# Rescheduling the differential-attention stage: lambda and gain constants computed earlier in the mixer, statistics and normalisation spread over the projection groups, and score, transpose, value and output steps replaced by an explicit placement table

A Trainium2 kernel in Tile, reviewed for correctness before it was run.

## The reference

~~~python
import jax, jax.numpy as jnp
from jax import lax
import numpy as np
D_MODEL = 1024
BATCH = 1
SEQ = 256
DEPTH = 1
CHUNK = 64
SG_BLOCK = 128
A_WIDTH = 1024
A_GROUPS = 8
A_GROUP_DIM = A_WIDTH // A_GROUPS
B_WIDTH = 1024
B_GROUPS = 8
CONV_WIDTH = 3
D_FF = 4 * D_MODEL
N_BRANCHES = 2
EPS = 1e-6
IN_COLS = 2 * A_WIDTH + 3 * B_WIDTH + N_BRANCHES * D_MODEL
def rmsnorm(x, g):
    xf = x.astype(jnp.float32)
    y = xf * lax.rsqrt(jnp.mean(xf * xf, axis=-1, keepdims=True) + EPS)
    return (y * g.astype(jnp.float32)).astype(x.dtype)
def chunk_mask():
    c = jnp.arange(SG_BLOCK) // CHUNK
    return c[None, :] <= c[:, None]
def spatial_gating(u, v, w_s, b_s):
    bsz, s, _ = v.shape
    vb = v.reshape(bsz, s // SG_BLOCK, SG_BLOCK, A_GROUPS, A_GROUP_DIM)
    w = jnp.where(chunk_mask()[None], w_s, jnp.zeros_like(w_s))
    mixed = jnp.einsum('gij,bnjgc->bnigc', w, vb) + b_s.T[None, None, :, :, None]
    return u * mixed.reshape(bsz, s, A_WIDTH)
def causal_dwconv(z, w):
    s = z.shape[1]
    zp = jnp.pad(z, ((0, 0), (CONV_WIDTH - 1, 0), (0, 0)))
    y = w[0] * zp[:, 0:s]
    for k in range(1, CONV_WIDTH):
        y = y + w[k] * zp[:, k:k + s]
    return y
def first_inputs(seed: int = 0) -> dict:
    key = jax.random.key(seed)
    ks = jax.random.split(key, 16)
    f32 = jnp.float32
    nrm = lambda k, shape, scale: jax.random.normal(k, shape, f32) * scale
    return {
        "x": nrm(ks[0], (BATCH, SEQ, D_MODEL), 1.0),
        "norm_mix_g": 1.0 + nrm(ks[1], (DEPTH, D_MODEL), 0.1),
        "w_in": nrm(ks[2], (DEPTH, D_MODEL, IN_COLS), D_MODEL ** -0.5),
        "b_gate": nrm(ks[3], (DEPTH, N_BRANCHES * D_MODEL), 0.01),
        "norm_v_g": 1.0 + nrm(ks[4], (DEPTH, A_WIDTH), 0.1),
        "w_s": nrm(ks[5], (DEPTH, A_GROUPS, SG_BLOCK, SG_BLOCK), SG_BLOCK ** -0.5),
        "b_s": 1.0 + nrm(ks[6], (DEPTH, A_GROUPS, SG_BLOCK), 0.1),
        "conv_w": nrm(ks[7], (DEPTH, CONV_WIDTH, B_WIDTH), CONV_WIDTH ** -0.5),
        "w_proj_a": nrm(ks[8], (DEPTH, A_WIDTH, D_MODEL), A_WIDTH ** -0.5),
        "w_proj_b": nrm(ks[9], (DEPTH, B_WIDTH, D_MODEL), B_WIDTH ** -0.5),
        "w_out": nrm(ks[10], (DEPTH, D_MODEL, D_MODEL), D_MODEL ** -0.5),
        "norm_ff_g": 1.0 + nrm(ks[11], (DEPTH, D_MODEL), 0.1),
        "w_ff1": nrm(ks[12], (DEPTH, D_MODEL, D_FF), D_MODEL ** -0.5),
        "w_ff2": nrm(ks[13], (DEPTH, D_FF, D_MODEL), D_FF ** -0.5),
        "norm_final_g": 1.0 + nrm(ks[14], (D_MODEL,), 0.1),
    }
def first_block(x, norm_mix_g, w_in, b_gate, norm_v_g, w_s, b_s, conv_w, w_proj_a, w_proj_b,
              w_out, norm_ff_g, w_ff1, w_ff2, norm_final_g):
    split_at = [A_WIDTH, 2 * A_WIDTH, 2 * A_WIDTH + B_WIDTH, 2 * A_WIDTH + 2 * B_WIDTH,
                2 * A_WIDTH + 3 * B_WIDTH, 2 * A_WIDTH + 3 * B_WIDTH + D_MODEL]
    for l in range(DEPTH):
        h = rmsnorm(x, norm_mix_g[l])
        proj = jnp.einsum('bsd,dc->bsc', h, w_in[l])
        u, v, bg, cg, xs, ga, gb = jnp.split(proj, split_at, axis=-1)
        ga = ga + b_gate[l, :D_MODEL]
        gb = gb + b_gate[l, D_MODEL:]
        u = jax.nn.gelu(u, approximate=False)
        v = rmsnorm(jax.nn.gelu(v, approximate=False), norm_v_g[l])
        a = spatial_gating(u, v, w_s[l], b_s[l])
        c = bg * causal_dwconv(cg * xs, conv_w[l])
        m = (jax.nn.sigmoid(ga) * jnp.einsum('bsc,cd->bsd', a, w_proj_a[l])
             + jax.nn.sigmoid(gb) * jnp.einsum('bsc,cd->bsd', c, w_proj_b[l]))
        x = x + jnp.einsum('bsd,de->bse', m, w_out[l])
        hf = rmsnorm(x, norm_ff_g[l])
        z = jax.nn.relu(jnp.einsum('bsd,df->bsf', hf, w_ff1[l]))
        x = x + jnp.einsum('bsf,fd->bsd', z * z, w_ff2[l])
    return rmsnorm(x, norm_final_g)
DEPTH_2 = 2
Q_BLOCK = 128
ROPE_THETA = 500000.0
NORM_EPS = 1e-6
N_MIXERS = 2
DA_HEADS = 8
DA_HEAD_DIM = D_MODEL // (2 * DA_HEADS)
DA_ROT = DA_HEAD_DIM // 4
MLA_HEADS = 16
MLA_Q_RANK = 384
MLA_KV_RANK = 256
MLA_NOPE = 64
MLA_ROPE = 32
MLA_V = 64
FFN_HIDDEN = 2816
N_DA_LAYERS = (DEPTH_2 + N_MIXERS - 1) // N_MIXERS
N_MLA_LAYERS = DEPTH_2 // N_MIXERS
def rms_norm(x, g):
    xf = x.astype(jnp.float32)
    y = xf * lax.rsqrt(jnp.mean(xf * xf, axis=-1, keepdims=True) + NORM_EPS)
    return (y * g.astype(jnp.float32)).astype(x.dtype)
def rope_tables(seq_len, rot_dim):
    inv = ROPE_THETA ** (-jnp.arange(0, rot_dim, 2, dtype=jnp.float32) / rot_dim)
    ang = jnp.arange(seq_len, dtype=jnp.float32)[:, None] * inv[None, :]
    return jnp.cos(ang), jnp.sin(ang)
def apply_rope(x, cos, sin):
    shape = (x.shape[1],) + (1,) * (x.ndim - 3) + (cos.shape[-1],)
    c = cos.reshape(shape).astype(x.dtype)
    s = sin.reshape(shape).astype(x.dtype)
    x1, x2 = jnp.split(x, 2, axis=-1)
    return jnp.concatenate([x1 * c - x2 * s, x2 * c + x1 * s], axis=-1)
def chunk_mask_2(blk, seq_len):
    q_pos = blk * Q_BLOCK + jnp.arange(Q_BLOCK)
    k_pos = jnp.arange(seq_len)
    return (k_pos[None, :] // CHUNK) <= (q_pos[:, None] // CHUNK)
def to_blocks(t):
    b, s = t.shape[0], t.shape[1]
    return jnp.moveaxis(t.reshape((b, s // Q_BLOCK, Q_BLOCK) + t.shape[2:]), 1, 0)
def from_blocks(t):
    t = jnp.moveaxis(t, 0, 1)
    return t.reshape((t.shape[0], t.shape[1] * t.shape[2]) + t.shape[3:])
def masked_softmax(s, mask):
    s = jnp.where(mask, s, jnp.finfo(jnp.float32).min)
    return jax.nn.softmax(s, axis=-1)
def diff_attention(h, w_qkv, lq1, lk1, lq2, lk2, subln_g, w_o, lambda_init, cos, sin):
    b, s, _ = h.shape
    qkv = h @ w_qkv
    q, k, v = jnp.split(qkv, 3, axis=-1)
    q = q.reshape(b, s, DA_HEADS, 2, DA_HEAD_DIM)
    k = k.reshape(b, s, DA_HEADS, 2, DA_HEAD_DIM)
    v = v.reshape(b, s, DA_HEADS, 2 * DA_HEAD_DIM)
    q = jnp.concatenate([apply_rope(q[..., :DA_ROT], cos, sin), q[..., DA_ROT:]], axis=-1)
    k = jnp.concatenate([apply_rope(k[..., :DA_ROT], cos, sin), k[..., DA_ROT:]], axis=-1)
    lam = (jnp.exp(jnp.sum(lq1.astype(jnp.float32) * lk1.astype(jnp.float32)))
           - jnp.exp(jnp.sum(lq2.astype(jnp.float32) * lk2.astype(jnp.float32)))
           + lambda_init)
    scale = DA_HEAD_DIM ** -0.5
    def block(args):
        qb, blk = args
        sc = jnp.einsum('bqhcd,bkhcd->bhcqk', qb, k).astype(jnp.float32) * scale
        p = masked_softmax(sc, chunk_mask_2(blk, s)[None, None, None])
        a = p[:, :, 0] - lam * p[:, :, 1]
        return jnp.einsum('bhqk,bkhe->bqhe', a.astype(v.dtype), v)
    nb = s // Q_BLOCK
    o = from_blocks(lax.map(block, (to_blocks(q), jnp.arange(nb))))
    o = rms_norm(o, subln_g) * (1.0 - lambda_init)
    return o.reshape(b, s, D_MODEL) @ w_o
def mla_attention(h, w_in, q_norm_g, kv_norm_g, w_uq, w_ukv, w_o, cos, sin):
    b, s, _ = h.shape
    proj = h @ w_in
    c_q = rms_norm(proj[..., :MLA_Q_RANK], q_norm_g)
    c_kv = rms_norm(proj[..., MLA_Q_RANK:MLA_Q_RANK + MLA_KV_RANK], kv_norm_g)
    k_pe = apply_rope(proj[..., MLA_Q_RANK + MLA_KV_RANK:], cos, sin)
    q = (c_q @ w_uq).reshape(b, s, MLA_HEADS, MLA_NOPE + MLA_ROPE)
    q_nope = q[..., :MLA_NOPE]
    q_pe = apply_rope(q[..., MLA_NOPE:], cos, sin)
    kv = (c_kv @ w_ukv).reshape(b, s, MLA_HEADS, MLA_NOPE + MLA_V)
    k_nope = kv[..., :MLA_NOPE]
    v = kv[..., MLA_NOPE:]
    scale = (MLA_NOPE + MLA_ROPE) ** -0.5
    def block(args):
        qn, qp, blk = args
        sc = (jnp.einsum('bqhd,bkhd->bhqk', qn, k_nope)
              + jnp.einsum('bqhr,bkr->bhqk', qp, k_pe)).astype(jnp.float32) * scale
        p = masked_softmax(sc, chunk_mask_2(blk, s)[None, None])
        return jnp.einsum('bhqk,bkhe->bqhe', p.astype(v.dtype), v)
    nb = s // Q_BLOCK
    o = from_blocks(lax.map(block, (to_blocks(q_nope), to_blocks(q_pe), jnp.arange(nb))))
    return o.reshape(b, s, MLA_HEADS * MLA_V) @ w_o
def conv_ffn(h, w_up, conv_w, conv_b, w_down):
    u = h @ w_up
    c = lax.conv_general_dilated(
        u, conv_w[:, None, :].astype(u.dtype), window_strides=(1,),
        padding=[(CONV_WIDTH - 1, 0)], dimension_numbers=('NWC', 'WIO', 'NWC'),
        feature_group_count=u.shape[-1]) + conv_b
    g, val = jnp.split(c, 2, axis=-1)
    return (jax.nn.silu(g) * val) @ w_down
def second_inputs(seed: int = 0) -> dict:
    key = jax.random.key(seed)
    ks = jax.random.split(key, 24)
    f32 = jnp.float32
    def nrm(k, shape, scale):
        return jax.random.normal(k, shape, f32) * scale
    def gain(k, shape):
        return 1.0 + 0.01 * jax.random.normal(k, shape, f32)
    mla_in = MLA_Q_RANK + MLA_KV_RANK + MLA_ROPE
    return {
        "x": jax.random.normal(ks[0], (BATCH, SEQ, D_MODEL), f32),
        "attn_norm_g": gain(ks[1], (DEPTH_2, D_MODEL)),
        "ffn_norm_g": gain(ks[2], (DEPTH_2, D_MODEL)),
        "da_w_qkv": nrm(ks[3], (N_DA_LAYERS, D_MODEL, 3 * D_MODEL), D_MODEL ** -0.5),
        "da_lam_q1": nrm(ks[4], (N_DA_LAYERS, DA_HEAD_DIM), 0.1),
        "da_lam_k1": nrm(ks[5], (N_DA_LAYERS, DA_HEAD_DIM), 0.1),
        "da_lam_q2": nrm(ks[6], (N_DA_LAYERS, DA_HEAD_DIM), 0.1),
        "da_lam_k2": nrm(ks[7], (N_DA_LAYERS, DA_HEAD_DIM), 0.1),
        "da_subln_g": gain(ks[8], (N_DA_LAYERS, 2 * DA_HEAD_DIM)),
        "da_w_o": nrm(ks[9], (N_DA_LAYERS, D_MODEL, D_MODEL), D_MODEL ** -0.5),
        "mla_w_in": nrm(ks[10], (N_MLA_LAYERS, D_MODEL, mla_in), D_MODEL ** -0.5),
        "mla_q_norm_g": gain(ks[11], (N_MLA_LAYERS, MLA_Q_RANK)),
        "mla_kv_norm_g": gain(ks[12], (N_MLA_LAYERS, MLA_KV_RANK)),
        "mla_w_uq": nrm(ks[13], (N_MLA_LAYERS, MLA_Q_RANK, MLA_HEADS * (MLA_NOPE + MLA_ROPE)), MLA_Q_RANK ** -0.5),
        "mla_w_ukv": nrm(ks[14], (N_MLA_LAYERS, MLA_KV_RANK, MLA_HEADS * (MLA_NOPE + MLA_V)), MLA_KV_RANK ** -0.5),
        "mla_w_o": nrm(ks[15], (N_MLA_LAYERS, MLA_HEADS * MLA_V, D_MODEL), (MLA_HEADS * MLA_V) ** -0.5),
        "ffn_w_up": nrm(ks[16], (DEPTH_2, D_MODEL, 2 * FFN_HIDDEN), D_MODEL ** -0.5),
        "ffn_conv_w": nrm(ks[17], (DEPTH_2, CONV_WIDTH, 2 * FFN_HIDDEN), CONV_WIDTH ** -0.5),
        "ffn_conv_b": nrm(ks[18], (DEPTH_2, 2 * FFN_HIDDEN), 0.01),
        "ffn_w_down": nrm(ks[19], (DEPTH_2, FFN_HIDDEN, D_MODEL), FFN_HIDDEN ** -0.5),
        "final_norm_g": gain(ks[20], (D_MODEL,)),
    }
def second_block(x, attn_norm_g, ffn_norm_g, da_w_qkv, da_lam_q1, da_lam_k1, da_lam_q2, da_lam_k2,
              da_subln_g, da_w_o, mla_w_in, mla_q_norm_g, mla_kv_norm_g, mla_w_uq, mla_w_ukv,
              mla_w_o, ffn_w_up, ffn_conv_w, ffn_conv_b, ffn_w_down, final_norm_g):
    s = x.shape[1]
    cos_da, sin_da = rope_tables(s, DA_ROT)
    cos_mla, sin_mla = rope_tables(s, MLA_ROPE)
    for i in range(DEPTH_2):
        h = rms_norm(x, attn_norm_g[i])
        j = i // N_MIXERS
        if i % N_MIXERS == 0:
            lambda_init = 0.8 - 0.6 * float(np.exp(-0.3 * i))
            x = x + diff_attention(h, da_w_qkv[j], da_lam_q1[j], da_lam_k1[j], da_lam_q2[j],
                                   da_lam_k2[j], da_subln_g[j], da_w_o[j], lambda_init,
                                   cos_da, sin_da)
        else:
            x = x + mla_attention(h, mla_w_in[j], mla_q_norm_g[j], mla_kv_norm_g[j],
                                  mla_w_uq[j], mla_w_ukv[j], mla_w_o[j], cos_mla, sin_mla)
        h = rms_norm(x, ffn_norm_g[i])
        x = x + conv_ffn(h, ffn_w_up[i], ffn_conv_w[i], ffn_conv_b[i], ffn_w_down[i])
    return rms_norm(x, final_norm_g)
def setup_inputs(seed=0):
    out = dict(first_inputs(seed))
    for name, value in second_inputs(seed + 1).items():
        if name != "x":
            out[name + "_2"] = value
    return out
def reference(
    x, norm_mix_g, w_in, b_gate, norm_v_g, w_s, b_s, conv_w, w_proj_a, w_proj_b, w_out,
    norm_ff_g, w_ff1, w_ff2, norm_final_g, attn_norm_g_2, ffn_norm_g_2, da_w_qkv_2, da_lam_q1_2,
    da_lam_k1_2, da_lam_q2_2, da_lam_k2_2, da_subln_g_2, da_w_o_2, mla_w_in_2, mla_q_norm_g_2,
    mla_kv_norm_g_2, mla_w_uq_2, mla_w_ukv_2, mla_w_o_2, ffn_w_up_2, ffn_conv_w_2, ffn_conv_b_2,
    ffn_w_down_2, final_norm_g_2,
):
    x = first_block(
        x, norm_mix_g, w_in, b_gate, norm_v_g, w_s, b_s, conv_w, w_proj_a, w_proj_b, w_out,
        norm_ff_g, w_ff1, w_ff2, norm_final_g,
    )
    return second_block(
        x, attn_norm_g_2, ffn_norm_g_2, da_w_qkv_2, da_lam_q1_2, da_lam_k1_2, da_lam_q2_2,
        da_lam_k2_2, da_subln_g_2, da_w_o_2, mla_w_in_2, mla_q_norm_g_2, mla_kv_norm_g_2,
        mla_w_uq_2, mla_w_ukv_2, mla_w_o_2, ffn_w_up_2, ffn_conv_w_2, ffn_conv_b_2,
        ffn_w_down_2, final_norm_g_2,
    )
_drawn_inputs = setup_inputs
def setup_inputs(seed=0):
    import zlib
    import numpy as np
    out = dict(_drawn_inputs(seed))
    spreads = {}
    factors = {'b_gate': 8.0,
     'attn_norm_g_2': 5.714,
     'ffn_norm_g_2': 7.228,
     'da_lam_q1_2': 8.0,
     'da_lam_k1_2': 3.233,
     'da_lam_q2_2': 2.768,
     'da_subln_g_2': 7.923,
     'mla_q_norm_g_2': 25.026,
     'mla_kv_norm_g_2': 30.852,
     'ffn_conv_b_2': 6.789,
     'final_norm_g_2': 32.211}
    for name, (base, spread) in spreads.items():
        noise = np.random.default_rng([zlib.crc32(name.encode()), seed]).standard_normal(out[name].shape)
        drawn = base * np.exp(spread * noise) if base else spread * noise
        out[name] = __import__('jax').numpy.asarray(drawn.astype(out[name].dtype))
    for name, factor in factors.items():
        out[name] = (out[name] * factor).astype(out[name].dtype)
    return out
~~~

## The kernel before

This version passed the check below.

Parts that the change does not touch are left out, as marked.

~~~python
from collections import deque
from contextlib import ExitStack
import numpy as np
import concourse.bass as bass
import concourse.tile as tile
from concourse import mybir
from concourse._compat import with_exitstack
F32 = mybir.dt.float32
F32R = mybir.dt.float32r
AF = mybir.ActivationFunctionType
ALU = mybir.AluOpType
AX = mybir.AxisListType
P = 128
T = 256
D = 1024
KD = D // P
EPS = 1e-6
CONV = 3
FF_T = 32
HID_T = 22
HID = HID_T * P
DA_SCALE = 64 ** -0.5
MLA_SCALE = 96 ** -0.5
LAMBDA_INIT = 0.8 - 0.6 * float(np.exp(-0.3 * 0))
WARM = 8
NEG = float(np.finfo(np.float32).min)
_PAR = [
# ... lines 28 to 36 left out
PAR_N = _n
# ... lines 38 to 66 left out
class Builder:
    AHEAD = 3
    UNIT_BUFS = 7
    RAW_BUFS = 6
    RAW_AHEAD = 5
    def __init__(self, ctx, tc, a):
# ... lines 73 to 75 left out
        self.const = ent(tc.tile_pool(name="const", bufs=1))
        self.rawp = ent(tc.tile_pool(name="raw", bufs=self.RAW_BUFS))
        self.unitp = ent(tc.tile_pool(name="unit", bufs=self.UNIT_BUFS))
        self.act = ent(tc.tile_pool(name="act", bufs=1))
        self.ps = ent(tc.tile_pool(name="ps", bufs=1, space=bass.MemoryType.PSUM))
# ... lines 81 to 84 left out
    def t(self, shape, tag, bufs, dt=F32):
        return self.act.tile(shape, dt, tag=tag, bufs=bufs, name=self.name(tag))
# ... lines 87 to 92 left out
    def mm_bank(self):
        return self.ps.tile([P, 2, T], F32, tag="mm", bufs=4, name=self.name("mm"))
    def at_bank(self):
        return self.ps.tile([P, 2, T], F32, tag="at", bufs=4, name=self.name("at"))
    def par(self, name, i=0):
        c = PAR_AT[name] + i
        return self.par_sb[:, c:c + 1]
# ... lines 100 to 108 left out
    def run(self):
# ... lines 110 to 122 left out
        def load_to(i):
            while done["raw"] <= min(i, len(raws) - 1):
# ... lines 125 to 127 left out
                r.tile = self.rawp.tile([P, 1024], F32, tag="raw", name=self.name("raw"))
# ... lines 129 to 132 left out
        def split_to(i):
            while done["split"] <= min(i, len(order) - 1):
# ... lines 135 to 137 left out
                hi = self.unitp.tile([P, 1024], F32R, tag="hi", name=self.name("hi"))
                lo = self.unitp.tile([P, 1024], F32R, tag="lo", name=self.name("lo"))
# ... lines 140 to 155 left out
    def mm3(self, out, wh, wl, xh, xl, start, stop):
        self.mm(out, wh, xh, start, False)
        self.mm(out, wh, xl, False, False)
        self.mm(out, wl, xh, False, stop)
    def cols(self, banks, u, n, kk, stride, xh, xl, first, last, tiles=None):
        for c in tiles if tiles is not None else range(n):
            o = kk * stride + c * P
            self.mm3(banks[c // 2][:, c % 2, :], u.hi[:, o:o + P], u.lo[:, o:o + P], xh, xl,
                     first and c % 2 == 0, last)
    def group(self, units, banks, ncol, xh, xl, nk=KD, between=None, bank=None):
        per = nk // len(units)
        for k in range(nk):
# ... lines 168 to 174 left out
            for f in (between or {}).get(k, ()):
                self.step(f)
    def rows(self, units, banks, ks, first, last, xh, xl, final=None):
        bank = self.row_bank
        if final is None:
# ... lines 180 to 186 left out
        for pr in range(4):
# ... lines 188 to 194 left out
            self.step(fn, *units)
    def norm_in(self, gain, second=None):
        self.xh = self.b8(F32R)
        self.xl = self.b8(F32R)
# ... lines 199 to 201 left out
    def square_sum(self, pr, acc, sq):
# ... lines 203 to 205 left out
        return acc
    def norm_pair(self, pr, squares=True):
        nc = self.nc
        for k in (2 * pr, 2 * pr + 1):
# ... lines 210 to 236 left out
    def sum_by_token(self, ss):
        ps = self.at_bank()
        for b in range(2):
            self.nc.tensor.matmul(ps[:, 0, b:b + 1], ss[:, b * P:(b + 1) * P], self.ones[:, 0:1],
                                  start=True, stop=True)
        return ps[:, 0, 0:2]
    def mean_sq(self, ss, n):
        ms = self.t([P, 2], "tiny", 16)
        self.nc.vector.tensor_scalar(ms, self.sum_by_token(ss), 1.0 / n, EPS, op0=ALU.mult,
                                     op1=ALU.add)
        return ms
    def rsqrt(self, ms, n=2):
        r = self.t([P, n], f"tiny{n}", 16)
        self.nc.gpsimd.tensor_tensor(r, ms, self.mhalf[:, :n], op=ALU.pow)
        return r
    def diag(self, r):
        d = self.t([P, 2, P], "diag", 2)
        for b in range(2):
            self.nc.vector.tensor_scalar(d[:, b, :], self.ident, r[:, b:b + 1], None, op0=ALU.mult)
        return d
    def bcast(self, d, tag="rbc"):
        ps = self.at_bank()
        self.nc.tensor.matmul(ps[:, 0, :], self.ones, d.rearrange("p b j -> p (b j)"),
                              start=True, stop=True)
        out = self.t([P, T], tag, 2)
        self.nc.scalar.copy(out, ps[:, 0, :])
        return out
    def over2(self, ap):
        return ap.unsqueeze(1).to_broadcast([P, 2, T])
    def scaled(self, bank, r):
        o = self.t2()
        self.nc.vector.tensor_tensor(o, bank, self.over2(r), op=ALU.mult)
        return o
    def halves(self, src, hi, lo, eng=None):
        self.nc.scalar.copy(hi, src)
        (eng or self.nc.vector).tensor_tensor(lo, src, hi.bitcast(F32), op=ALU.subtract)
    def residual(self, pr, bank):
        xp = self.x[:, 2 * pr:2 * pr + 2, :]
        self.nc.vector.tensor_tensor(xp, bank, xp, op=ALU.add)
    def preload(self, func):
        self.nc.scalar.activation(self.t([P, 8], "pre", 2), self.mhalf, func)
    def setup(self):
        nc, a = self.nc, self.a
        self.xg = self.const.tile([P, 8 + 8 * T], F32, name="xg")
        self.x = self.xg[:, 8:].rearrange("p (k t) -> p k t", t=T)
        self.ones = self.const.tile([P, P], F32, name="ones")
        self.mhalf = self.const.tile([P, 8], F32, name="mhalf")
        nc.vector.memset(self.mhalf, -0.5)
        self.preload(AF.Gelu)
        nc.gpsimd.memset(self.ones, 1.0)
        ps = self.at_bank()
        for _ in range(WARM):
            nc.tensor.matmul(ps[:, 0, 0:P], self.ones, self.ones, start=True, stop=True)
        self.par_sb = self.const.tile([P, PAR_N], F32, name="par")
        self.ident = self.const.tile([P, P], F32, name="ident")
        self.wsT = self.b4([8, P])
        self.bs = self.b4([8, P])
        self.da_tab = self.const.tile([P, 2, T], F32, name="da_tab")
        self.kp_tab = self.const.tile([P, 2, T], F32, name="kp_tab")
# ... lines 296 to 298 left out
        self.before = {k: [piece(k)] for k in range(4)}
        self.before[4] = [(self.par_sb, a["par"]), (self.ident, a["ident"])]
        self.before[8] = [(self.wsT, a["wsT"]), (self.bs, a["bs"])]
        self.before[40] = [(self.da_tab, a["da_tab"]), (self.kp_tab, a["kp_tab"])]
        self.gg = self.const.tile([P, 8], F32, name="gg")
    def first_norm(self):
# ... lines 305 to 307 left out
        for pr in range(4):
            self.norm_squares(pr)
    def stats(self, out, n=D, ss=None):
        def one():
            out["rt"] = self.rsqrt(self.mean_sq((ss or (lambda: self.ss[:, 0, :]))(), n))
            out["d"] = self.diag(out["rt"])
        def two():
            out["r"] = self.bcast(out["d"])
        return one, two
    def token_group(self, units, banks, nk, xh, xl, first=None, between=None):
        per = nk // len(units)
        for k in range(nk):
# ... lines 320 to 330 left out
            self.step(fn, u)
            for f in (between or {}).get(k, ()):
                self.step(f)
    def mixer(self):
# ... lines 335 to 339 left out
        st = {}
        one, two = self.stats(st)
        bufs = {}
        vb = [[], []]
        def v_evac(h):
            if h == 0:
                bufs["v"] = self.t([P, 2, D], "b8", 7)
                bufs["ssv"] = self.t([P, 2, 2], "ssv", 1)
            v = bufs["v"]
            for b in range(2):
                o = v[:, b, h * 512:(h + 1) * 512]
                nc.scalar.activation(o, vb[h][b].rearrange("p a t -> p (a t)"), AF.Gelu,
                                     scale=st["rt"][:, b:b + 1])
                sq = self.t2()
                nc.scalar.activation(sq.rearrange("p a t -> p (a t)"), o, AF.Square,
                                     accum_out=bufs["ssv"][:, h, b:b + 1])
        def v_norm():
            s = bufs["ssv"]
            ms = self.t([P, 2], "tiny", 16)
            nc.vector.tensor_tensor(ms, s[:, 0, :], s[:, 1, :], op=ALU.add)
            nc.vector.tensor_scalar(ms, ms, 1.0 / D, EPS, op0=ALU.mult, op1=ALU.add)
            r = self.rsqrt(ms)
            for b in range(2):
                nc.vector.tensor_scalar(bufs["v"][:, b, :], bufs["v"][:, b, :], r[:, b:b + 1], None,
                                        op0=ALU.mult)
        self.token_group(g[0], vb[0], KD, xh, xl)
        self.step(one)
        self.token_group(g[1], vb[1], KD, xh, xl, between={3: (two, lambda: v_evac(0))})
        self.step(lambda: v_evac(1))
        self.step(v_norm)
        ub = [[], []]
        def u_evac(h):
            if h == 0:
                bufs["u"] = self.b8()
            for i in range(2):
                t = self.scaled(ub[h][i], st["r"])
                nc.scalar.activation(bufs["u"][:, 4 * h + 2 * i:4 * h + 2 * i + 2, :], t, AF.Gelu)
        for h in range(2):
            self.group(g[2 + h], ub[h], 4, xh, xl)
            self.step(lambda h=h: u_evac(h))
        def gating(pr):
            if pr == 0:
                nc.gpsimd.memset(self.wsT[64:128, :, 0:64], 0.0)
                bufs["ah"], bufs["al"] = self.b8(F32R), self.b8(F32R)
            ps = self.at_bank()
            v4 = ps.rearrange("p a (n i) -> p a n i", n=2)
            for j in range(2):
                gi = 2 * pr + j
                for n in range(2):
                    nc.tensor.matmul(v4[:, j, n, :], bufs["v"][:, n, gi * P:(gi + 1) * P],
                                     self.wsT[:, gi, :], start=True, stop=True)
            t = self.t2()
            for j in range(2):
                gi = 2 * pr + j
                nc.vector.scalar_tensor_tensor(
                    out=t[:, j, :].rearrange("p (n i) -> p n i", n=2), in0=v4[:, j, :, :],
                    scalar=self.par("g_v", gi),
                    in1=self.bs[:, gi, :].unsqueeze(1).to_broadcast([P, 2, P]),
                    op0=ALU.mult, op1=ALU.add)
            sl = slice(2 * pr, 2 * pr + 2)
            nc.gpsimd.tensor_tensor(t, t, bufs["u"][:, sl, :], op=ALU.mult)
            self.halves(t, bufs["ah"][:, sl, :], bufs["al"][:, sl, :])
        cb = [[] for _ in range(4)]
        def r2():
            st["r2"] = self.t([P, T], "rbc", 2)
            nc.gpsimd.tensor_tensor(st["r2"], st["r"], st["r"], op=ALU.mult)
        def cx_evac(j):
            if j == 0:
# ... lines 408 to 411 left out
            for i in range(2):
                k = 2 * j + i
                self.conv(bufs["y"][:, k, :], z[:, i, :], "conv_a", k, 8, None)
        self.step(r2)
        for j in range(4):
            self.group(g[4 + j], cb[j], 4, xh, xl, between={4: (lambda j=j: gating(j),)})
            self.step(lambda j=j: cx_evac(j))
        bb = [[], []]
        def b_evac(h):
            if h == 0:
                bufs["ch"], bufs["cl"] = self.b8(F32R), self.b8(F32R)
            for i in range(2):
                sl = slice(4 * h + 2 * i, 4 * h + 2 * i + 2)
                y = self.t2()
                nc.gpsimd.tensor_tensor(y, bufs["y"][:, sl, :], self.over2(st["r"]), op=ALU.mult)
                c = self.t2()
                nc.vector.tensor_tensor(c, bb[h][i], y, op=ALU.mult)
                self.halves(c, bufs["ch"][:, sl, :], bufs["cl"][:, sl, :])
        for h in range(2):
            self.group(g[8 + h], bb[h], 4, xh, xl)
            self.step(lambda h=h: b_evac(h))
        wa = self.weights(a["w_proj_a"], 2048, 2)
        wb = self.weights(a["w_proj_b"], 2048, 2)
        m = {}
        for h in range(2):
            sg = {}
            for s in range(2):
                bk = []
                self.group(g[10 + 2 * s + h], bk, 4, xh, xl)
                def s_evac(s=s, bk=bk, h=h, sg=sg):
                    sg[s] = self.b4([4, T])
                    for i in range(2):
                        t = self.scaled(bk[i], st["r"])
                        for j in range(2):
                            c = 2 * i + j
                            nc.scalar.activation(sg[s][:, c, :], t[:, j, :], AF.Sigmoid,
                                                 bias=self.par("b_gate", 8 * s + 4 * h + c))
                self.step(s_evac)
            pa, pb = [], []
            self.group(wa[4 * h:4 * h + 4], pa, 4,
                       lambda k: bufs["ah"][:, k, :], lambda k: bufs["al"][:, k, :])
            self.group(wb[4 * h:4 * h + 4], pb, 4,
                       lambda k: bufs["ch"][:, k, :], lambda k: bufs["cl"][:, k, :])
            def m_evac(h=h, pa=pa, pb=pb, sg=sg):
                m[h] = (self.b4([4, T], F32R), self.b4([4, T], F32R))
                for i in range(2):
# ... lines 458 to 460 left out
                    nc.vector.tensor_tensor(t_, pb[i], sg[1][:, sl, :], op=ALU.mult)
                    nc.vector.tensor_tensor(t, t, t_, op=ALU.add)
                    self.halves(t, m[h][0][:, sl, :], m[h][1][:, sl, :])
            self.step(m_evac)
        wo = self.weights(a["w_out"], 2048, 2)
        ob = []
        mh, ml = lambda k: m[k // 4][0][:, k % 4, :], lambda k: m[k // 4][1][:, k % 4, :]
        self.row_bank = self.at_bank
        self.rows(wo[:5], ob, range(5), 0, 7, mh, ml)
        def final(pr, bank):
            if pr == 0:
                self.norm_in(lambda k: self.par("g_ff", k))
            self.residual(pr, bank)
            self.norm_pair(pr)
        self.rows(wo[5:], ob, range(5, 8), 0, 7, mh, ml, final)
    def conv(self, y, z, name, k, n, bias):
        nc = self.nc
        w = [self.par(name, i * n + k) for i in range(3)]
        if bias is None:
            nc.scalar.activation(y, z, AF.Copy, scale=w[2])
        else:
            nc.scalar.activation(y, z, AF.Identity, scale=w[2], bias=bias)
        for d in (1, 2):
            nc.vector.scalar_tensor_tensor(out=y[:, d:], in0=z[:, :T - d], scalar=w[2 - d],
                                           in1=y[:, d:], op0=ALU.mult, op1=ALU.add)
    def ff(self):
        nc, a = self.nc, self.a
# ... lines 488 to 490 left out
        st, z, fb, ob = {}, {}, [[] for _ in range(8)], []
        one, two = self.stats(st)
        def z_evac(g):
            z[g] = (self.b4([4, T], F32R), self.b4([4, T], F32R))
            for i in range(2):
# ... lines 496 to 498 left out
                nc.vector.scalar_tensor_tensor(out=q, in0=t, scalar=0.0, in1=t, op0=ALU.max,
                                               op1=ALU.mult)
                self.halves(q, z[g][0][:, sl, :], z[g][1][:, sl, :], nc.gpsimd)
        zh, zl = lambda k: z[k // 4][0][:, k % 4, :], lambda k: z[k // 4][1][:, k % 4, :]
        def final(pr, bank):
            if pr == 0:
                self.norm_in(lambda k: self.gg[:, k:k + 1], lambda k: self.par("g_fin", k))
                p = PAR_AT
                nc.vector.tensor_tensor(self.gg, self.par_sb[:, p["g_fin"]:p["g_fin"] + 8],
                                        self.par_sb[:, p["g_attn0"]:p["g_attn0"] + 8], op=ALU.mult)
            self.residual(pr, bank)
            self.norm_pair(pr)
        def second(g):
            ks = range(4 * g, 4 * g + 4)
            self.row_bank = self.at_bank
            if g < 7:
                self.rows(w2[4 * g:4 * g + 4], ob, ks, 0, FF_T - 1, zh, zl)
            else:
                self.rows(w2[4 * g:4 * g + 4], ob, ks, 0, FF_T - 1, zh, zl, final)
        for g in range(8):
            if g == 1:
                self.step(one)
            self.group(w1[4 * g:4 * g + 4], fb[g], 4, xh, xl,
                       between={3: (two, lambda: z_evac(0))} if g == 1 else None)
            if g:
                self.step(lambda g=g: z_evac(g))
                second(g - 1)
        second(7)
    def diff_attention(self):
        nc, a = self.nc, self.a
        wv = self.weights(a["da_v"], 2048, 2)
        wqk = self.weights(a["da_qk"], 2048, 2)
        xh, xl = lambda k: self.xh[:, k, :], lambda k: self.xl[:, k, :]
        st, bufs = {}, {}
        def one():
            ma = self.mean_sq(self.ss[:, 0, :], D)
            mb = self.at_bank()
            for b in range(2):
                nc.tensor.matmul(mb[:, 0, b:b + 1], self.ssb[:, 0, b * P:(b + 1) * P],
                                 self.ones[:, 0:1], start=True, stop=True)
            r = self.rsqrt(ma)
            q = self.t([P, 2], "tiny", 16)
            nc.vector.tensor_tensor(q, r, r, op=ALU.mult)
            nc.vector.tensor_tensor(q, mb[:, 0, 0:2], q, op=ALU.mult)
            nc.vector.tensor_scalar(q, q, 1.0 / D, EPS, op0=ALU.mult, op1=ALU.add)
            rb = self.rsqrt(q)
            rt = self.t([P, 2], "tiny", 16)
            nc.vector.tensor_tensor(rt, r, rb, op=ALU.mult)
            st["rt"] = rt
            st["d"] = (self.diag(r), self.diag(rt))
            lam = self.par_sb[:64, PAR_AT["lam"]:PAR_AT["lam"] + 4].rearrange("p (a b) -> p a b", b=2)
            pr = self.t([64, 2], "lamp", 1)
            nc.vector.tensor_tensor(pr, lam[:, :, 0], lam[:, :, 1], op=ALU.mult)
            ps = self.at_bank()
            nc.tensor.matmul(ps[:, 0, 0:2], self.ones[:64, :], pr, start=True, stop=True)
            e = self.t([P, 2], "lame", 1)
            nc.scalar.activation(e, ps[:, 0, 0:2], AF.Exp)
            nl = self.const.tile([P, 1], F32, name="neg_lam")
            nc.vector.tensor_tensor(nl, e[:, 1:2], e[:, 0:1], op=ALU.subtract)
            nc.vector.tensor_scalar(nl, nl, -LAMBDA_INIT, None, op0=ALU.add)
            st["nl"] = nl
            gs = self.const.tile([P, 1], F32, name="g_sub")
            nc.vector.tensor_scalar(gs, self.par("g_sub"), 1.0 - LAMBDA_INIT, None, op0=ALU.mult)
            st["gs"] = gs
        def two():
            rx = self.bcast(st["d"][0])
            st["r"] = self.bcast(st["d"][1])
            st["rx"] = rx
            st["cs"] = self.t2()
            nc.gpsimd.tensor_tensor(st["cs"], self.da_tab, self.over2(st["r"]), op=ALU.mult)
        def normed():
            for pr in range(4):
                xp = self.x[:, 2 * pr:2 * pr + 2, :]
                for j in range(2):
                    nc.scalar.activation(xp[:, j, :], xp[:, j, :], AF.Copy,
                                         scale=self.par("g_fin", 2 * pr + j))
                nc.gpsimd.tensor_tensor(xp, xp, self.over2(st["rx"]), op=ALU.mult)
        vb = [[], []]
        def v_evac(h):
            if h == 0:
                bufs["v"] = self.t([P, 2, D], "b8", 7)
                bufs["oh"], bufs["ol"] = self.b8(F32R), self.b8(F32R)
            for b in range(2):
                nc.scalar.activation(bufs["v"][:, b, h * 512:(h + 1) * 512],
                                     vb[h][b].rearrange("p a t -> p (a t)"), AF.Copy,
                                     scale=st["rt"][:, b:b + 1])
        self.token_group(wv[:4], vb[0], KD, xh, xl)
        self.step(one)
        mask = [i + 8 if i < 8 else i - 8 if i < 16 else i for i in range(32)]
        qk, pp, inv, aT, ot = {}, {}, {}, {}, {}
        def qk_evac(p, bk):
            qk[p] = [self.rope(bk[i], st["cs"][:, 0, :], st["cs"][:, 1, :], mask) for i in range(2)]
        def scores(n):
            q, k = qk[n // 2]
            h = n % 2
            e = self.b4([2, 384])
            mx, nm, sm = (self.t([P, 2, 2], t, 4) for t in ("mx", "nm", "sm"))
            bk = []
            for c in range(2):
                o = slice(64 * c, 64 * c + 64)
                b = self.at_bank()
                ps = b.rearrange("p a t -> p (a t)")
                nc.tensor.matmul(ps[:, 0:P], q[o, h, 0:P], k[o, h, 0:P], start=True, stop=True)
                nc.tensor.matmul(ps[:, P:384], q[o, h, P:T], k[o, h, :], start=True, stop=True)
                nc.vector.memset(b[0:64, :, 64:128], NEG)
                bk.append(ps)
            blocks = (slice(0, P), slice(P, 384))
            for c in range(2):
                for i, sl in enumerate(blocks):
                    nc.vector.tensor_reduce(mx[:, i, c:c + 1], bk[c][:, sl], axis=AX.X, op=ALU.max,
                                            negate=True)
            nc.vector.tensor_scalar(nm, mx, DA_SCALE, None, op0=ALU.mult)
            for c in range(2):
                for i, sl in enumerate(blocks):
                    nc.scalar.activation(e[:, c, sl], bk[c][:, sl], AF.Exp, scale=DA_SCALE,
                                         bias=nm[:, i, c:c + 1], accum_out=sm[:, i, c:c + 1])
            rs = self.t([P, 2, 2], "rs", 8)
            nc.vector.reciprocal(rs, sm)
            ra = self.t([P, 2], "ra", 4)
            nc.vector.scalar_tensor_tensor(out=ra, in0=sm[:, :, 0], scalar=st["nl"],
                                           in1=rs[:, :, 1], op0=ALU.mult, op1=ALU.mult)
            for i, sl in enumerate(blocks):
                nc.vector.scalar_tensor_tensor(
                    out=e[:, 0, sl], in0=e[:, 1, sl], scalar=ra[:, i:i + 1], in1=e[:, 0, sl],
                    op0=ALU.mult, op1=ALU.add)
            inv[n] = rs
            pp[n] = e
        def trans(p):
            aT[p] = []
            for h in range(2):
                ps = self.at_bank().rearrange("p a t -> p (a t)")
                for i in range(3):
                    nc.tensor.transpose(ps[:, i * P:(i + 1) * P], pp[2 * p + h][:, 0, i * P:(i + 1) * P],
                                        self.ident)
                t = self.t([P, 384], "t2", 10)
                nc.scalar.copy(t, ps[:, 0:384])
                aT[p].append(t)
        def values(p):
            ps = self.at_bank()
            o4 = ps.rearrange("p h (b e) -> p h b e", b=2)
            for h in range(2):
                c = slice((2 * p + h) * P, (2 * p + h + 1) * P)
                v, t = bufs["v"], aT[p][h]
                nc.tensor.matmul(o4[:, h, 0, :], t[:, 0:P], v[:, 0, c], start=True, stop=True)
                nc.tensor.matmul(o4[:, h, 1, :], t[:, P:2 * P], v[:, 0, c], start=True, stop=False)
                nc.tensor.matmul(o4[:, h, 1, :], t[:, 2 * P:3 * P], v[:, 1, c], start=False, stop=True)
            s = self.t([P, 4], "so", 8)
            j = self.t2()
            j4 = j.rearrange("p h (b e) -> p h b e", b=2)
            for h in range(2):
                for b in range(2):
                    nc.scalar.activation(j4[:, h, b, :], o4[:, h, b, :], AF.Square,
                                         accum_out=s[:, 2 * h + b:2 * h + b + 1])
            q = self.t([P, 4], "so", 8)
            for h in range(2):
                i0 = inv[2 * p + h][:, :, 0]
                nc.vector.tensor_tensor(q[:, 2 * h:2 * h + 2], i0, i0, op=ALU.mult)
            nc.vector.tensor_tensor(s, s, q, op=ALU.mult)
            nc.vector.tensor_scalar(s, s, 1.0 / P, EPS, op0=ALU.mult, op1=ALU.add)
            r = self.rsqrt(s, 4)
            for h in range(2):
                rh = r[:, 2 * h:2 * h + 2]
                nc.vector.tensor_tensor(rh, rh, inv[2 * p + h][:, :, 0], op=ALU.mult)
            o = self.t2()
            for h in range(2):
                for b in range(2):
                    nc.scalar.activation(o.rearrange("p h (b e) -> p h b e", b=2)[:, h, b, :],
                                         o4[:, h, b, :], AF.Copy,
                                         scale=r[:, 2 * h + b:2 * h + b + 1])
            ot[p] = o
        def out_t(p):
            ps = self.at_bank()
            for h in range(2):
                for b in range(2):
                    nc.tensor.transpose(ps[:, h, b * P:(b + 1) * P], ot[p][:, h, b * P:(b + 1) * P],
                                        self.ident)
            sl = slice(2 * p, 2 * p + 2)
            nc.scalar.activation(bufs["oh"][:, sl, :], ps, AF.Copy, scale=st["gs"])
            nc.vector.scalar_tensor_tensor(out=bufs["ol"][:, sl, :], in0=ps, scalar=st["gs"],
                                           in1=bufs["oh"][:, sl, :].bitcast(F32),
                                           op0=ALU.mult, op1=ALU.subtract)
        L = lambda f, p: (lambda: f(p))
        for p in range(4):
            bt = {}
            if p == 0:
                bt[2] = (two, lambda: v_evac(0))
                bt[6] = (normed,)
            if p >= 1:
                bt[4] = (L(scores, 2 * p - 2),)
                bt[5] = (L(scores, 2 * p - 1),)
            if p >= 2:
                bt[3] = (L(trans, p - 2),)
                bt[6] = (L(values, p - 2),)
                bt[7] = (L(out_t, p - 2),)
            bk = []
            self.group(wqk[4 * p:4 * p + 4], bk, 4, xh, xl, between=bt)
            self.step(lambda p=p, bk=bk: qk_evac(p, bk))
        self.token_group(wv[4:], vb[1], KD, xh, xl,
                         between={0: (L(trans, 2),), 2: (L(scores, 6),), 4: (L(scores, 7),)})
        self.step(lambda: v_evac(1))
        wo = self.weights(a["da_w_o"], 2048, 2)
        oh, ol = lambda k: bufs["oh"][:, k, :], lambda k: bufs["ol"][:, k, :]
        ob = []
        self.row_bank = self.mm_bank
        def row(k):
            self.rows(wo[k:k + 1], ob, (k,), 0, 7, oh, ol)
        row(0)
        self.step(L(values, 2))
        row(1)
        self.step(L(trans, 3))
        row(2)
        self.step(L(out_t, 2))
        self.step(L(values, 3))
        row(3)
        row(4)
        self.step(L(out_t, 3))
        row(5)
        def final(pr, bank):
            if pr == 0:
                self.norm_in(lambda k: self.par("g_ffn0", k))
            self.residual(pr, bank)
            self.norm_pair(pr)
        self.rows(wo[6:8], ob, (6, 7), 0, 7, oh, ol, final)
    def rope(self, bank, c, s, mask):
        nc = self.nc
        o = self.t2()
        sw = self.t2()
        cc = c if len(c.shape) == 3 else self.over2(c)
        ss = s if len(s.shape) == 3 else self.over2(s)
        nc.vector.stream_shuffle(sw, bank, mask)
        nc.vector.tensor_tensor(o, bank, cc, op=ALU.mult)
        nc.gpsimd.tensor_tensor(sw, sw, ss, op=ALU.mult)
        nc.vector.tensor_tensor(o, o, sw, op=ALU.add)
        return o
    def conv_ffn(self, i, final=None):
        nc, a = self.nc, self.a
        wu = self.weights(a[f"ffn_up{i}"], 2048, 2)
        wd = self.weights(a[f"ffn_down{i}"], 2048, 2)
        xh, xl = lambda k: self.xh[:, k, :], lambda k: self.xl[:, k, :]
        st, h, ub, ob = {}, {}, [[] for _ in range(11)], []
        one, two = self.stats(st)
        def evac(g):
            hb = self.b4([2, 2, T], F32R)
            h[g] = (hb[:, 0], hb[:, 1])
            y = []
            for s in range(2):
                z = self.scaled(ub[g][s], st["r"])
                o = self.t2()
                for j in range(2):
                    k = HID_T * s + 2 * g + j
                    self.conv(o[:, j, :], z[:, j, :], f"conv{i}", k, 44, self.par(f"cb{i}", k))
                if s == 0:
                    nc.scalar.activation(o, o, AF.Silu)
                y.append(o)
            nc.gpsimd.tensor_tensor(y[0], y[0], y[1], op=ALU.mult)
            self.halves(y[0], h[g][0], h[g][1])
        hh, hl = lambda k: h[k // 2][0][:, k % 2, :], lambda k: h[k // 2][1][:, k % 2, :]
        def down(g):
            units, ks = wd[2 * g:2 * g + 2], (2 * g, 2 * g + 1)
            if final:
                self.row_bank = self.at_bank
                self.rows(units, ob, ks, 0, HID_T - 1, hh, hl, final if g == 10 else None)
            else:
                self.last_rows(units, ob, ks, hh, hl)
        for g in range(11):
            if g == 1:
                self.step(one)
            bt = {}
            if g == 1:
                bt[3] = (two, lambda: evac(0))
                if not final:
                    for k in range(4):
                        bt[4 + k] = (lambda k=k: self.turn_x(k // 2, k % 2),)
            self.group(wu[4 * g:4 * g + 4], ub[g], 4, xh, xl, between=bt)
            if g:
                self.step(lambda g=g: evac(g))
# ... lines 775 to 778 left out
    def turn_x(self, b, c):
        nc = self.nc
        if b == 0 and c == 0:
# ... lines 782 to 784 left out
            self.last_sq = self.t([P, 2, 2], "lsq", 1)
        ps = self.at_bank().rearrange("p a t -> p (a t)")
        for i in range(4):
            nc.tensor.transpose(ps[:, i * P:(i + 1) * P],
                                self.x[:, 4 * c + i, b * P:(b + 1) * P], self.ident)
        o = b * D + c * 512
        nc.scalar.copy(self.xt[:, o:o + 512], ps)
    def last_rows(self, units, banks, ks, xh, xl):
        def add(b, c):
            ps = banks[2 * b + c].rearrange("p a t -> p (a t)")
            for u, k in zip(units, ks):
                h, l = xh(k)[:, b * P:(b + 1) * P], xl(k)[:, b * P:(b + 1) * P]
                cs = slice(c * 512, c * 512 + 512)
                self.mm(ps, h, u.hi[:, cs], k == 0, False)
                self.mm(ps, h, u.lo[:, cs], False, False)
                self.mm(ps, l, u.hi[:, cs], False, k == HID_T - 1)
        def fn():
            if not banks:
                banks.extend(self.at_bank() for _ in range(4))
            for b in range(2):
                for c in range(2):
                    add(b, c)
                    if ks[-1] == HID_T - 1:
                        self.last_piece(b, c, banks[2 * b + c].rearrange("p a t -> p (a t)"))
        self.step(fn, *units)
    def last_piece(self, b, c, ps):
        nc = self.nc
        o = b * D + c * 512
        y = self.xt[:, o:o + 512]
        nc.vector.tensor_tensor(y, ps, y, op=ALU.add)
        sq = self.t([P, 512], "t2", 10)
        nc.scalar.activation(sq, y, AF.Square, accum_out=self.last_sq[:, b, c:c + 1])
        g = self.g_last[:, c * 512:c * 512 + 512]
        if c == 0:
            s = self.last_sq[:, b, 0:1]
            nc.vector.tensor_scalar(s, s, 1.0 / D, EPS, op0=ALU.mult, op1=ALU.add)
            nc.vector.tensor_tensor(y, y, g, op=ALU.mult)
            return
        ms = self.t([P, 1], "tiny1", 16)
        nc.vector.scalar_tensor_tensor(out=ms, in0=self.last_sq[:, b, 1:2], scalar=1.0 / D,
                                       in1=self.last_sq[:, b, 0:1], op0=ALU.mult, op1=ALU.add)
        r = self.rsqrt(ms, 1)
        nc.vector.tensor_tensor(y, y, g, op=ALU.mult)
        y0 = self.xt[:, b * D:b * D + 512]
        nc.scalar.activation(y0, y0, AF.Copy, scale=r)
        nc.scalar.dma_start(out=self.a["out"][b, :, 0:512], in_=y0)
        nc.vector.tensor_scalar(y, y, r, None, op0=ALU.mult)
        nc.sync.dma_start(out=self.a["out"][b, :, 512:D], in_=y)
    def mla(self):
# ... lines 834 to 840 left out
        st, skv, sq_, bufs = {}, {}, {}, {}
        one, two = self.stats(st)
        swap = [(i + 16) % 32 for i in range(32)]
        w_v[1].eng = nc.gpsimd
        kvb, cqb = [], []
        def tables():
# ... lines 847 to 911 left out
        vb, kb = [[], []], [[], []]
        def v_evac(h):
            for b in range(2):
                nc.scalar.copy(bufs["v"][:, b, h * 512:(h + 1) * 512],
# ... lines 916 to 939 left out
        def v_group(h):
            self.token_group(w_v[h:h + 1], vb[h], 2, kh, kl)
            self.step(lambda: v_evac(h))
        def scores(p):
            pp[p] = []
            for h in range(2):
# ... lines 946 to 965 left out
                pp[p].append(e)
        def trans(p):
            pT[p] = []
            for h in range(2):
# ... lines 970 to 975 left out
                pT[p].append(t)
        def values(p):
            ps = self.at_bank()
            for h in range(2):
# ... lines 980 to 990 left out
        L = lambda f, p: self.step(lambda: f(p))
# ... lines 992 to 1030 left out
@with_exitstack
def tile_kernel(ctx: ExitStack, tc: tile.TileContext, a):
    Builder(ctx, tc, a).build()
def _cols(w, groups, kper):
# ... lines 1035 to 1115 left out
def kernel(**inputs):
# ... lines 1117 to 1120 left out
    a = {n: nc.dram_tensor(f"in_{n}", v.shape, mybir.dt.from_np(v.dtype), kind="ExternalInput").ap()
         for n, v in arrays.items()}
    a["out"] = nc.dram_tensor("out_0", (2, P, D), F32, kind="ExternalOutput").ap()
# ... lines 1124 to 1128 left out
~~~

## The change

The change aims to keep TensorE fed through the differential-attention layer. The lambda scalar and the scaled sub-norm gain depend only on parameters, so a new `lambdas` step computes them during the mixer. The statistics step `one` moves inside the first value group, and `normed` is split into four pieces spread over the second query/key group. A table `at` places the score, transpose, value and output steps between the matmuls, so that more attention work overlaps the projection groups and less is left for the output rows.

~~~diff
--- before.py
+++ after.py
@@ -376,8 +376,9 @@
                 nc.scalar.activation(bufs["u"][:, 4 * h + 2 * i:4 * h + 2 * i + 2, :], t, AF.Gelu)
         for h in range(2):
             self.group(g[2 + h], ub[h], 4, xh, xl)
             self.step(lambda h=h: u_evac(h))
+        self.step(self.lambdas)
         def gating(pr):
             if pr == 0:
                 nc.gpsimd.memset(self.wsT[64:128, :, 0:64], 0.0)
                 bufs["ah"], bufs["al"] = self.b8(F32R), self.b8(F32R)
@@ -523,8 +524,24 @@
             if g:
                 self.step(lambda g=g: z_evac(g))
                 second(g - 1)
         second(7)
+    def lambdas(self):
+        nc = self.nc
+        lam = self.par_sb[:64, PAR_AT["lam"]:PAR_AT["lam"] + 4].rearrange("p (a b) -> p a b", b=2)
+        pr = self.t([64, 2], "lamp", 1)
+        nc.vector.tensor_tensor(pr, lam[:, :, 0], lam[:, :, 1], op=ALU.mult)
+        ps = self.at_bank()
+        nc.tensor.matmul(ps[:, 0, 0:2], self.ones[:64, :], pr, start=True, stop=True)
+        e = self.t([P, 2], "lame", 1)
+        nc.scalar.activation(e, ps[:, 0, 0:2], AF.Exp)
+        nl = self.const.tile([P, 1], F32, name="neg_lam")
+        nc.vector.tensor_tensor(nl, e[:, 1:2], e[:, 0:1], op=ALU.subtract)
+        nc.vector.tensor_scalar(nl, nl, -LAMBDA_INIT, None, op0=ALU.add)
+        self.neg_lam = nl
+        gs = self.const.tile([P, 1], F32, name="g_sub")
+        nc.vector.tensor_scalar(gs, self.par("g_sub"), 1.0 - LAMBDA_INIT, None, op0=ALU.mult)
+        self.g_sub = gs
     def diff_attention(self):
         nc, a = self.nc, self.a
         wv = self.weights(a["da_v"], 2048, 2)
         wqk = self.weights(a["da_qk"], 2048, 2)
@@ -545,35 +562,20 @@
             rt = self.t([P, 2], "tiny", 16)
             nc.vector.tensor_tensor(rt, r, rb, op=ALU.mult)
             st["rt"] = rt
             st["d"] = (self.diag(r), self.diag(rt))
-            lam = self.par_sb[:64, PAR_AT["lam"]:PAR_AT["lam"] + 4].rearrange("p (a b) -> p a b", b=2)
-            pr = self.t([64, 2], "lamp", 1)
-            nc.vector.tensor_tensor(pr, lam[:, :, 0], lam[:, :, 1], op=ALU.mult)
-            ps = self.at_bank()
-            nc.tensor.matmul(ps[:, 0, 0:2], self.ones[:64, :], pr, start=True, stop=True)
-            e = self.t([P, 2], "lame", 1)
-            nc.scalar.activation(e, ps[:, 0, 0:2], AF.Exp)
-            nl = self.const.tile([P, 1], F32, name="neg_lam")
-            nc.vector.tensor_tensor(nl, e[:, 1:2], e[:, 0:1], op=ALU.subtract)
-            nc.vector.tensor_scalar(nl, nl, -LAMBDA_INIT, None, op0=ALU.add)
-            st["nl"] = nl
-            gs = self.const.tile([P, 1], F32, name="g_sub")
-            nc.vector.tensor_scalar(gs, self.par("g_sub"), 1.0 - LAMBDA_INIT, None, op0=ALU.mult)
-            st["gs"] = gs
         def two():
             rx = self.bcast(st["d"][0])
             st["r"] = self.bcast(st["d"][1])
             st["rx"] = rx
             st["cs"] = self.t2()
-            nc.gpsimd.tensor_tensor(st["cs"], self.da_tab, self.over2(st["r"]), op=ALU.mult)
-        def normed():
-            for pr in range(4):
-                xp = self.x[:, 2 * pr:2 * pr + 2, :]
-                for j in range(2):
-                    nc.scalar.activation(xp[:, j, :], xp[:, j, :], AF.Copy,
-                                         scale=self.par("g_fin", 2 * pr + j))
-                nc.gpsimd.tensor_tensor(xp, xp, self.over2(st["rx"]), op=ALU.mult)
+            nc.vector.tensor_tensor(st["cs"], self.da_tab, self.over2(st["r"]), op=ALU.mult)
+        def normed(pr):
+            xp = self.x[:, 2 * pr:2 * pr + 2, :]
+            for j in range(2):
+                nc.scalar.activation(xp[:, j, :], xp[:, j, :], AF.Copy,
+                                     scale=self.par("g_fin", 2 * pr + j))
+            nc.gpsimd.tensor_tensor(xp, xp, self.over2(st["rx"]), op=ALU.mult)
         vb = [[], []]
         def v_evac(h):
             if h == 0:
                 bufs["v"] = self.t([P, 2, D], "b8", 7)
@@ -581,10 +583,9 @@
             for b in range(2):
                 nc.scalar.activation(bufs["v"][:, b, h * 512:(h + 1) * 512],
                                      vb[h][b].rearrange("p a t -> p (a t)"), AF.Copy,
                                      scale=st["rt"][:, b:b + 1])
-        self.token_group(wv[:4], vb[0], KD, xh, xl)
-        self.step(one)
+        self.token_group(wv[:4], vb[0], KD, xh, xl, between={6: (one,)})
         mask = [i + 8 if i < 8 else i - 8 if i < 16 else i for i in range(32)]
         qk, pp, inv, aT, ot = {}, {}, {}, {}, {}
         def qk_evac(p, bk):
             qk[p] = [self.rope(bk[i], st["cs"][:, 0, :], st["cs"][:, 1, :], mask) for i in range(2)]
@@ -614,9 +615,9 @@
                                          bias=nm[:, i, c:c + 1], accum_out=sm[:, i, c:c + 1])
             rs = self.t([P, 2, 2], "rs", 8)
             nc.vector.reciprocal(rs, sm)
             ra = self.t([P, 2], "ra", 4)
-            nc.vector.scalar_tensor_tensor(out=ra, in0=sm[:, :, 0], scalar=st["nl"],
+            nc.vector.scalar_tensor_tensor(out=ra, in0=sm[:, :, 0], scalar=self.neg_lam,
                                            in1=rs[:, :, 1], op0=ALU.mult, op1=ALU.mult)
             for i, sl in enumerate(blocks):
                 nc.vector.scalar_tensor_tensor(
                     out=e[:, 0, sl], in0=e[:, 1, sl], scalar=ra[:, i:i + 1], in1=e[:, 0, sl],
@@ -672,43 +673,40 @@
                 for b in range(2):
                     nc.tensor.transpose(ps[:, h, b * P:(b + 1) * P], ot[p][:, h, b * P:(b + 1) * P],
                                         self.ident)
             sl = slice(2 * p, 2 * p + 2)
-            nc.scalar.activation(bufs["oh"][:, sl, :], ps, AF.Copy, scale=st["gs"])
-            nc.vector.scalar_tensor_tensor(out=bufs["ol"][:, sl, :], in0=ps, scalar=st["gs"],
+            nc.scalar.activation(bufs["oh"][:, sl, :], ps, AF.Copy, scale=self.g_sub)
+            nc.vector.scalar_tensor_tensor(out=bufs["ol"][:, sl, :], in0=ps, scalar=self.g_sub,
                                            in1=bufs["oh"][:, sl, :].bitcast(F32),
                                            op0=ALU.mult, op1=ALU.subtract)
         L = lambda f, p: (lambda: f(p))
+        at = {
+            0: {1: (two, lambda: v_evac(0))},
+            1: {1: (L(normed, 0),), 3: (L(normed, 1),), 5: (L(normed, 2),), 6: (L(scores, 0),),
+                7: (L(scores, 1), L(normed, 3))},
+            2: {3: (L(trans, 0),), 6: (L(values, 0), L(scores, 2)), 7: (L(scores, 3),)},
+            3: {1: (L(out_t, 0),), 3: (L(trans, 1),), 6: (L(values, 1), L(scores, 4)),
+                7: (L(scores, 5),)},
+        }
         for p in range(4):
-            bt = {}
-            if p == 0:
-                bt[2] = (two, lambda: v_evac(0))
-                bt[6] = (normed,)
-            if p >= 1:
-                bt[4] = (L(scores, 2 * p - 2),)
-                bt[5] = (L(scores, 2 * p - 1),)
-            if p >= 2:
-                bt[3] = (L(trans, p - 2),)
-                bt[6] = (L(values, p - 2),)
-                bt[7] = (L(out_t, p - 2),)
             bk = []
-            self.group(wqk[4 * p:4 * p + 4], bk, 4, xh, xl, between=bt)
+            self.group(wqk[4 * p:4 * p + 4], bk, 4, xh, xl, between=at.get(p))
             self.step(lambda p=p, bk=bk: qk_evac(p, bk))
         self.token_group(wv[4:], vb[1], KD, xh, xl,
-                         between={0: (L(trans, 2),), 2: (L(scores, 6),), 4: (L(scores, 7),)})
+                         between={1: (L(out_t, 1),), 3: (L(trans, 2),), 5: (L(scores, 6),),
+                                  6: (L(values, 2),), 7: (L(scores, 7),)})
         self.step(lambda: v_evac(1))
         wo = self.weights(a["da_w_o"], 2048, 2)
         oh, ol = lambda k: bufs["oh"][:, k, :], lambda k: bufs["ol"][:, k, :]
         ob = []
         self.row_bank = self.mm_bank
         def row(k):
             self.rows(wo[k:k + 1], ob, (k,), 0, 7, oh, ol)
         row(0)
-        self.step(L(values, 2))
+        self.step(L(out_t, 2))
         row(1)
         self.step(L(trans, 3))
         row(2)
-        self.step(L(out_t, 2))
         self.step(L(values, 3))
         row(3)
         row(4)
         self.step(L(out_t, 3))
~~~

## The check

The check is the build for the chip, then a run in the instruction-level simulator with its race detector on. The run must end, and the outputs must be finite and agree with the reference within bounds. The ways it can end:

A. it passes
B. a data race: two accesses to the same memory (SBUF, PSUM or DRAM) that nothing orders, a PSUM bank conflict among them
C. a semaphore race: a wait that different increments can meet, or an increment or clear that is not ordered with a wait and can change what the wait sees
D. deadlock or hang: instructions wait on each other for ever, whether the build finds the cycle, the simulator stops, or the run times out
E. NaN or inf turns up in an output or on the way
F. wrong values: finite, but they differ from the reference by more than the check allows
G. a read of memory that was never written or still holds another tile's data, or an access out of bounds
H. the build refuses the kernel: no space, an operand or instruction that the hardware rules do not allow, or a check of the builder such as low-precision accumulation
I. the chip stops the program with an error

## The review, before the run

The arithmetic is almost unchanged. The risk lies in the order of steps, because Tile derives dependencies from the order in which the code issues accesses. Every moved step must still follow its producers.

**Moved constants.** `lambdas` reads `self.par_sb`, whose load is queued at `self.before[4]`, and `self.ones` from setup. It runs after both `u_evac` steps. `self.neg_lam` and `self.g_sub` are bound when that step runs, long before `scores` and `out_t`. They sit in the `const` pool as before. Safe.

**Statistics.** `one` at k=6 of the first value group reads `self.ss` and `self.ssb`, which the previous `final` completed. `two` and `v_evac(0)` follow at k=1 of group 0, so `st["rt"]` and `st["d"]` exist. Safe.

**`normed` in pieces.** All four run in group 1, and `residual` first reads `self.x` in the last rows. `st["rx"]` and `st["r"]` fill the two `rbc` slots, and the next `bcast` belongs to the following FFN. Safe.

**Slots.** Tag `t2` has 10. The live tiles are `cs` (1), a `qk` pair (2), a pair from `trans` (2), one `ot`, and a few temporaries, which stays below 10. At most two score tiles `e` await a `trans`. `rs` has 8 slots for 8 heads. Each `at_bank` is drained within its own step. `v_evac(1)` and `qk_evac(3)` free the four `mm` banks for `row(0)`. There is no slot cycle.

**Order per pair.** `scores(2p)` and `scores(2p+1)` follow `qk_evac(p)` for every p. `trans(p)` follows both scores, `values(p)` follows `trans(p)`, and `out_t(p)` follows `values(p)`. These all hold.

**The value operand.** `values(p)` also reads `bufs["v"]`, which two steps fill. `v_evac(h)` writes `bufs["v"][:, b, h * 512:(h + 1) * 512]`. `values(p)` reads `c = slice((2 * p + h) * P, (2 * p + h + 1) * P)`:
- p=0 reads columns 0–255 and p=1 reads 256–511. `v_evac(0)` covers both.
- p=2 reads 512–767 and p=3 reads 768–1023. Only `v_evac(1)` writes these.

The old code ran `self.step(lambda: v_evac(1))`, then `row(0)`, then `values(2)`. The new code puts `6: (L(values, 2),)` inside `self.token_group(wv[4:], vb[1], ...)`. `self.step(lambda: v_evac(1))` still comes after the whole group. At k=6 the banks `vb[1]` have not received their k=7 contribution, and columns 512–1023 of `v` have no writer yet.

No semaphore can repair this. When `values(2)` is issued there is no earlier write of those columns to wait for. Tile orders the later write after the read, which keeps the wrong order and leaves no race. The placement itself is wrong: `values(2)` is issued before the evacuation, which needs the later k=7 matmuls.

The tile comes from tag `b8` with 7 slots. Those were all used in the mixer and `ff`, with tiles such as `xh`, `u`, `ah` and `ch`. The second half of the `v` slot therefore holds bytes of an earlier tile, not fresh NaN. The simulator should refuse the matmul `nc.tensor.matmul(o4[:, h, 0, :], t[:, 0:P], v[:, 0, c], ...)` at p=2, h=0, on columns 512–639. Without that guard, heads 4 and 5 would get finite wrong values.

`values(3)` still follows `v_evac(1)` and is safe. The place that deserves the least trust is the `between` table of the second value group.

**Numerics and engines.** Moving `cs` from GpSimd to VectorE is the same product with SBUF operands. Safe.

Chances: A 1%, B 1%, C 1%, D 1%, E 3%, F 4%, G 87%, H 1%, I 1%.

Forecast: G

## The result

The version read memory that it had not written, or went out of bounds.

~~~text
RuntimeError: Attempt to read data for sbuf tensor b8_696_5042 (id: 633) accessed memory that's potentially conflicting with
  - b8_115_696 (line 86, id: 116)
~~~

## The repair

A later version passed the same check. Against the failing version:

~~~diff
--- before.py
+++ after.py
@@ -687,33 +687,34 @@
             3: {1: (L(out_t, 0),), 3: (L(trans, 1),), 6: (L(values, 1), L(scores, 4)),
                 7: (L(scores, 5),)},
         }
         for p in range(4):
             bk = []
             self.group(wqk[4 * p:4 * p + 4], bk, 4, xh, xl, between=at.get(p))
             self.step(lambda p=p, bk=bk: qk_evac(p, bk))
         self.token_group(wv[4:], vb[1], KD, xh, xl,
                          between={1: (L(out_t, 1),), 3: (L(trans, 2),), 5: (L(scores, 6),),
-                                  6: (L(values, 2),), 7: (L(scores, 7),)})
+                                  7: (L(scores, 7),)})
         self.step(lambda: v_evac(1))
         wo = self.weights(a["da_w_o"], 2048, 2)
         oh, ol = lambda k: bufs["oh"][:, k, :], lambda k: bufs["ol"][:, k, :]
         ob = []
         self.row_bank = self.mm_bank
         def row(k):
             self.rows(wo[k:k + 1], ob, (k,), 0, 7, oh, ol)
         row(0)
-        self.step(L(out_t, 2))
+        self.step(L(values, 2))
         row(1)
         self.step(L(trans, 3))
+        self.step(L(out_t, 2))
         row(2)
+        row(3)
         self.step(L(values, 3))
-        row(3)
         row(4)
         self.step(L(out_t, 3))
         row(5)
         def final(pr, bank):
             if pr == 0:
                 self.norm_in(lambda k: self.par("g_ffn0", k))
             self.residual(pr, bank)
             self.norm_pair(pr)
         self.rows(wo[6:8], ob, (6, 7), 0, 7, oh, ol, final)
~~~

## Which parts matter

Each of these was run through the same check:

- only the part of the repair at lines 705 to 710 (from `self.step(L(out_t, 2))`) of the failing version: read memory that it had not written, or went out of bounds, as before

## Why

The fault is the entry `6: (L(values, 2),)` in the `between` table of the second value group, `self.token_group(wv[4:], vb[1], KD, xh, xl, ...)`. It issues `values(2)` before the values it needs exist.

`bufs["v"]` is one tile, allocated as `self.t([P, 2, D], "b8", 7)` and filled in two halves. `v_evac(h)` writes `bufs["v"][:, b, h * 512:(h + 1) * 512]`, so `v_evac(0)` fills columns 0–511 and `v_evac(1)` fills 512–1023.

`values(p)` reads `c = slice((2 * p + h) * P, (2 * p + h + 1) * P)`. With p=0 and p=1 that is 0–511. With p=2 it is 512–639 for h=0 and 640–767 for h=1, which only `v_evac(1)` writes.

In the failing version the order is:
1. The group's matmuls run through k=6.
2. `values(2)` runs and reads `v[:, 0, c]` and `v[:, 1, c]` at columns 512–767.
3. The k=7 matmuls complete the sums in `vb[1]`.
4. `self.step(lambda: v_evac(1))` writes columns 512–1023.

When step 2 is issued no write of those columns precedes it, so Tile has nothing to make it wait for. The tile already holds its slot through the writes of `v_evac(0)`. Columns 512–1023 of each of its two `b` blocks still carry bytes of an earlier tile of the same tag. That agrees with the message, in which a read of `b8_696_5042` meets bytes of `b8_115_696`. Line 86 is the `return self.act.tile(...)` of `t`, shared by many tiles, so it names no culprit.

The repair removes `6: (L(values, 2),)` and puts `self.step(L(values, 2))` after `row(0)`, which follows `v_evac(1)`. The columns are then written first and Tile records a real write-then-read dependency. This cures the fault and does not merely silence the check.

`out_t(2)` reads `ot[2]`, which `values(2)` sets, so it has to move behind the new place. The repair puts it after `trans(3)`. It still precedes `row(4)`, the first row that uses its output.

The run of a part tells something about how the two places of the repair divide. With only lines 705 to 710 changed, `values(2)` runs again after `row(0)`, but the early call at k=6 remains, and the check fails as before. The rest of the repair is therefore not enough without removing the early call. Removing it alone was not run. By the code it would leave `out_t(2)` without `ot[2]`, so the later call is needed too.

The exchange of `row(3)` and `values(3)` has nothing to do with the fault: `values(3)` follows `v_evac(1)` in both versions. A repair without that exchange was not run. The other parts of the change stay in the passing version, and so are not the cause: the early `lambdas` step, `one` at k=6, the split `normed`, `cs` on VectorE, and the `at` table.

The message names neither the instruction nor the columns. That `b8_696_5042` is `bufs["v"]` is an inference from the code and from the repair. Which earlier tensor `b8_115_696` was is not settled.

## On a chip

It would also do harm on a chip: the matmuls of `values(2)` would take whatever the earlier tile left in columns 512–767 of `bufs["v"]`, and heads 4 and 5 would be wrong with nothing ordering the read after the evacuation. This rests on the code alone; no chip run is shown, and whether the wrong values would be finite is not known.

## The review in hindsight

The review was right. The deciding step was to treat the value operand as two separately written halves and to compute the columns: "p=2 reads 512–767 and p=3 reads 768–1023. Only `v_evac(1)` writes these." It then placed `v_evac(1)` after the whole group, and so after k=6. A list of per-pair edges (scores, trans, values, out) would have passed the new order, as the review's own "These all hold" shows.

From the seven slots of `b8` it took it that the upper half holds an earlier tile's bytes. The message agrees with this, if `b8_696_5042` is `bufs["v"]`. The statement that all seven slots had been used was not counted out, and lines left out above would be needed to do so, but the result agrees with it. That heads 4 and 5 would be finite without the guard was asserted and not shown.

## What to carry to other kernels

When steps are moved earlier among other steps, list every operand each one reads, and for a tile filled in pieces compute the exact columns read and find the step that writes them. A framework that derives dependencies from issue order cannot make a read wait for a write issued later. A tile that already holds its slot through a first partial write can still carry an earlier tile's bytes elsewhere. When a repair adds a call at a correct place, check that the early call is gone as well: here the part of the repair that adds the later call, run without the removal, failed the check in the same way.
